# A change to a kernel

A Trainium2 kernel in Tile for eight cores. Each change is traced through the code before it is run; then its result is given, and at the end why.

## The inputs

From the reference program:

~~~python
D_MODEL = 2048
BATCH = 1
SEQ = 512
DEPTH = 1
CTX_LEN = 256
GRID_W = 64
N_MIXERS = 2
N_HEADS = 16
HEAD_DIM = D_MODEL // N_HEADS
WIN_ROWS = 8
WIN_COLS = 16
Q_COLS = 16
K_COLS = Q_COLS + WIN_COLS
POOL_WINDOWS = (2, 4, 8, 16)
N_POOL_GROUPS = len(POOL_WINDOWS)
POOL_GROUP = D_MODEL // N_POOL_GROUPS
D_FF = -(-8 * D_MODEL // (3 * 256)) * 256
N_ADA = 6
LN_EPS = 1e-5
DN_ALPHA = (2 * DEPTH) ** 0.25
DN_BETA = (8 * DEPTH) ** -0.25
N_NA_LAYERS = len([i for i in range(DEPTH) if i % N_MIXERS == 0])
N_POOL_LAYERS = DEPTH - N_NA_LAYERS
kernel_name = "hybrid_natten_pool_deepnorm_dit"
_drawn_inputs = setup_float32
def setup_float32(seed: int = 0) -> dict:
    key = jax.random.key(0)
    ks = jax.random.split(key, 20)
    f32 = jnp.float32
    def nrm(k, shape, s):
        return jax.random.normal(k, shape, f32) * s
    v_scale = jnp.concatenate([jnp.ones((2 * D_MODEL,), f32), jnp.full((D_MODEL,), DN_BETA, f32)])
    return {
        "x": nrm(ks[0], (BATCH, SEQ, D_MODEL), 1.0),
        "c": nrm(ks[1], (BATCH, D_MODEL), 1.0),
        "ctx": nrm(ks[2], (BATCH, CTX_LEN, D_MODEL), 1.0),
        "c_ctx": nrm(ks[3], (D_MODEL,), 1.0),
        "ada_w": nrm(ks[4], (DEPTH, D_MODEL, N_ADA * D_MODEL), 0.5 * D_MODEL ** -0.5),
        "ada_b": nrm(ks[5], (DEPTH, N_ADA * D_MODEL), 0.02),
        "ln_mix_g": 1.0 + nrm(ks[6], (DEPTH, D_MODEL), 0.02),
        "ln_mix_b": nrm(ks[7], (DEPTH, D_MODEL), 0.02),
        "ln_ffn_g": 1.0 + nrm(ks[8], (DEPTH, D_MODEL), 0.02),
        "ln_ffn_b": nrm(ks[9], (DEPTH, D_MODEL), 0.02),
        "na_w_qkv": nrm(ks[10], (N_NA_LAYERS, D_MODEL, 3 * D_MODEL), D_MODEL ** -0.5) * v_scale,
        "na_w_o": nrm(ks[11], (N_NA_LAYERS, D_MODEL, D_MODEL), DN_BETA * D_MODEL ** -0.5),
        "na_rpb": nrm(ks[12], (N_NA_LAYERS, N_HEADS, 2 * WIN_ROWS - 1, 2 * WIN_COLS - 1), 0.1),
        "pool_w": nrm(ks[13], (N_POOL_LAYERS, N_POOL_GROUPS, POOL_GROUP, POOL_GROUP), DN_BETA * POOL_GROUP ** -0.5),
        "pool_scale": 1.0 + nrm(ks[14], (N_POOL_LAYERS, D_MODEL), 0.05),
        "ffn_w_in": nrm(ks[15], (DEPTH, D_MODEL, 2 * D_FF), D_MODEL ** -0.5),
        "ffn_w_out": nrm(ks[16], (DEPTH, D_FF, D_MODEL), DN_BETA * D_FF ** -0.5),
    }
def setup_float32(seed=0):
    import zlib
    import numpy as np
    out = dict(_drawn_inputs(seed))
    spreads = {}
    factors = {'ctx': 7.255,
     'c_ctx': 3.069,
     'ada_b': 6.55,
     'ln_mix_g': 2.779,
     'ln_mix_b': 2.808,
     'ln_ffn_g': 23.764,
     'ln_ffn_b': 22.959,
     'na_rpb': 200.0}
    for name, (base, spread) in spreads.items():
        noise = np.random.default_rng([zlib.crc32(name.encode()), seed]).standard_normal(out[name].shape)
        drawn = base * np.exp(spread * noise) if base else spread * noise
        out[name] = __import__('jax').numpy.asarray(drawn.astype(out[name].dtype))
    for name, factor in factors.items():
        out[name] = (out[name] * factor).astype(out[name].dtype)
    return out
def setup_inputs():
    return {k: jnp.asarray(v).astype(jnp.bfloat16) for k, v in setup_float32(0).items()}
~~~

## The kernel

This version passes the check below.

~~~python
from contextlib import ExitStack
import concourse.bass as bass
from concourse import mybir
AXES = ("core_a", "core_b", "hbm")
GROUPS = [list(range(8))]
BF = mybir.dt.bfloat16
F32 = mybir.dt.float32
ACTF = mybir.ActivationFunctionType
ALU = mybir.AluOpType
ENG = mybir.EngineType
AX = mybir.AxisListType
ALPHA = 2.0 ** 0.25
EPS = 1e-5
NEG = -1e30
D = 2048
KT = 16
FF = 704
NWARM = 3
def input_shard_spec():
    return {
        "ctx": (None, None, AXES),
        "na_rpb": (None, AXES, None, None),
        "na_w_o": (None, None, AXES),
        "ffn_w_out": (None, AXES, None),
    }
def kernel(tc, ins, outs):
    nc = tc.nc
    out = outs[0]
    with ExitStack() as st:
        pp = st.enter_context(tc.sbuf_pool(name="persist", bufs=1))
        ps = st.enter_context(tc.psum_pool(name="psum", bufs=1))
        dp = st.enter_context(tc.tile_pool(name="dram", bufs=1, space=bass.MemoryType.DRAM))
        est = ExitStack()
        ep = est.enter_context(tc.sbuf_pool(name="early", bufs=1))
        def bank(shape, dt=F32, name="bk"):
            return ps.tile(shape, dt, tag="b", bufs=6, name=name)
        def abank(shape, dt=F32, name="ab"):
            return ps.tile(shape, dt, tag="a", bufs=2, name=name)
        st.enter_context(tc.manual_schedule(engines={ENG.PE, ENG.SP, ENG.Activation, ENG.DVE}))
        pid = nc.sync.partition_id()
        trig = []
        def behind(ins_, op, reason, cls=mybir.DependencyClass.NoSync):
            tc.add_manual_dep(ins_, op.ins.name, mybir.DependencyInfo(cls, mybir.DependencyReason.DATA), reason=reason)
        def xchg(dst, src, stream, after=None, **kw):
            with tc.collective(replica_groups=GROUPS, shared_outs=[dst], sems=1, stream=stream) as cc_:
                if after is not None:
                    behind(cc_.barrier_signals[0], after, "ready signal behind an urgent send")
                (recv,) = cc_.sems
                inc = cc_.remote_dma_broadcast_einops(dst, src, remote_sem=recv, **kw)
                trig.append(cc_.last_trigger)
                cc_.wait_inc(recv, inc, acquire=[dst])
        onesf = pp.tile([128, 128], F32, name="onesf")
        ident = pp.tile([128, 128], BF, name="ident")
        rep16 = pp.tile([16, 128], BF, name="rep16")
        blkq = pp.tile([128, 128], F32, name="blkq")
        ones_row = pp.tile([1, 128], BF, name="ones_row")
        epsc = pp.tile([128, 2], F32, name="epsc")
        neghalf = pp.tile([128, 1], F32, name="neghalf")
        pad = pp.tile([16, 2, 64], BF, name="pad")
        rpb = pp.tile([16, 2, 31], BF, name="rpb")
        mk16 = pp.tile([16, 3, 32], BF, name="mk16")
        c_sb = pp.tile([128, 2, 16], BF, name="c_sb")
        cs = ep.tile([128, 2, 256], BF, name="cs")
        nc.scalar.dma_start(out=cs[:], in_=ins["ctx"][0].rearrange("(t p) d -> p t d", p=128))
        nc.scalar.dma_start(out=c_sb[:, 0, :], in_=ins["c"][0].rearrange("(p t) -> p t", t=16))
        nc.scalar.dma_start(out=c_sb[:, 1, :], in_=ins["c_ctx"].rearrange("(p t) -> p t", t=16))
        nc.gpsimd.memset(rpb[:], 0.0)
        nc.gpsimd.memset(pad[:], 0.0)
        nc.gpsimd.memset(ones_row[:], 1.0)
        nc.gpsimd.memset(onesf[:], 1.0)
        nc.gpsimd.affine_select(out=ident[:], in_=onesf[:], pattern=[[1, 128]], compare_op=ALU.is_equal,
                                fill=0.0, base=0, channel_multiplier=-1)
        nc.gpsimd.affine_select(out=rep16[:], in_=onesf[0:16, :], pattern=[[0, 8], [1, 16]], compare_op=ALU.is_equal,
                                fill=0.0, base=0, channel_multiplier=-1)
        nc.gpsimd.memset(blkq[:], 1.0 / D)
        nc.gpsimd.affine_select(out=blkq[:], in_=blkq[:], pattern=[[-8, 16], [0, 8]], compare_op=ALU.is_ge,
                                fill=0.0, base=0, channel_multiplier=1)
        nc.gpsimd.affine_select(out=blkq[:], in_=blkq[:], pattern=[[8, 16], [0, 8]], compare_op=ALU.is_ge,
                                fill=0.0, base=7, channel_multiplier=-1)
        nc.gpsimd.memset(neghalf[:], -0.5)
        nc.gpsimd.memset(epsc[:, 0:1], 0.0)
        nc.gpsimd.memset(epsc[:, 1:2], EPS)
        nc.gpsimd.memset(mk16[:], 0.0)
        for s, j in ((0, 0), (1, 1), (2, 3)):
            m = mk16[:, s, :]
            if j == 1:
                nc.gpsimd.affine_select(out=m, in_=m, pattern=[[1, 32]], compare_op=ALU.is_ge, fill=NEG,
                                        base=0, channel_multiplier=-1)
                nc.gpsimd.affine_select(out=m, in_=m, pattern=[[-1, 32]], compare_op=ALU.is_ge, fill=NEG,
                                        base=15, channel_multiplier=1)
            elif j == 0:
                nc.gpsimd.affine_select(out=m, in_=m, pattern=[[1, 32]], compare_op=ALU.is_ge, fill=NEG,
                                        base=8, channel_multiplier=-1)
                nc.gpsimd.affine_select(out=m[:, 16:32], in_=m[:, 16:32], pattern=[[-1, 16]], compare_op=ALU.is_ge,
                                        fill=NEG, base=7 - 16, channel_multiplier=1)
            else:
                nc.gpsimd.affine_select(out=m[:, 0:16], in_=m[:, 0:16], pattern=[[1, 16]], compare_op=ALU.is_ge,
                                        fill=NEG, base=-8, channel_multiplier=-1)
                nc.gpsimd.affine_select(out=m, in_=m, pattern=[[-1, 32]], compare_op=ALU.is_ge, fill=NEG,
                                        base=23, channel_multiplier=1)
        nc.scalar.dma_start(out=rpb[1:16], in_=ins["na_rpb"][0].rearrange("h d x -> d h x"))
        nc.gpsimd.tensor_copy(pad[:, :, 17:48], rpb[:, :, ::-1])
        adaw = ins["ada_w"][0].rearrange("(p t) (s c) -> p t s c", t=16, s=6)
        adab = ins["ada_b"].rearrange("o (s c) -> o s c", s=6)
        cols = bass.ds(pid * 256, 256)
        ada1 = []
        def load_ada1(i):
            for s in range(2):
                t = ep.tile([128, 4, 256], BF, tag="ada", bufs=12, name="ada1")
                if i < 3:
                    nc.sync.dma_start(out=t[:], in_=adaw[:, 4 * i:4 * i + 4, s, cols])
                ada1.append(t)
            if i == 3:
                for u in range(2):
                    for s in range(2):
                        nc.sync.dma_start(out=ada1[6 + s][:, 2 * u:2 * u + 2],
                                          in_=adaw[:, 12 + 2 * u:14 + 2 * u, s, cols])
        xs = ep.tile([128, 4, 256], BF, name="xs")
        abrow = pp.tile([1, 2, 256], BF, name="abrow")
        accz = pp.tile([128, 4, 256], BF, name="accz")
        nc.gpsimd.memset(accz[:], 0.0)
        load_ada1(0)
        nc.sync.dma_start(out=xs[:], in_=ins["x"][0].rearrange("(t p) d -> p t d", p=128)[:, :, cols])
        load_ada1(1)
        load_ada1(2)
        nc.sync.dma_start(out=abrow[:], in_=adab[:, 0:2, cols])
        load_ada1(3)
        wq_d = ins["na_w_qkv"][0].rearrange("(k p) (s c) -> k p s c", p=128, s=3)
        wqkv = ep.tile([128, KT, 3, 256], BF, name="wqkv")
        KORD = [2 * R + i for i in range(2) for R in range(8)]
        wload = [nc.sync.dma_start(out=wqkv[:, kt], in_=wq_d[kt, :, :, cols]) for kt in KORD[:10]]
        scr = dp.tile([2, 16, 64], BF, name="scr")
        th = pp.tile([128, 2, 16], F32, name="th")
        nc.scalar.activation(th[:], c_sb[:], ACTF.Tanh, scale=0.5)
        nc.scalar.dma_start(out=scr[:].rearrange("h d x -> d h x"), in_=pad[:])
        bt = pp.tile([128, 2, 512], BF, name="bt")
        sap = scr[:]
        for h in range(2):
            nc.sync.dma_start(out=bt[:, h], in_=bass.AP(sap.tensor, sap.offset + 1024 * h + 49,
                                                        [[64, 8], [1, 16], [1, 512]]))
        for kt in KORD[10:]:
            nc.sync.dma_start(out=wqkv[:, kt], in_=wq_d[kt, :, :, cols])
        sc = pp.tile([128, 16, 2], BF, name="sc")
        s1 = pp.tile([128, 2, 16], F32, name="s1")
        nc.vector.scalar_tensor_tensor(s1[:], th[:], 1.0, c_sb[:], ALU.add, ALU.mult)
        nc.vector.tensor_scalar(sc[:].rearrange("p t v -> p v t"), s1[:], 0.5, None, ALU.mult)
        scf = pp.tile([128, 16], F32, name="scf")
        nc.vector.tensor_scalar(scf[:], s1[:, 0], 0.5, None, ALU.mult)
        onesb = pp.tile([128, 128], BF, name="onesb")
        nc.gpsimd.memset(onesb[:], 1.0)
        scz = pp.tile([128, 16, 32], BF, name="scz")
        nc.gpsimd.memset(scz[:], 0.0)
        nc.vector.tensor_copy(scz[:, :, 0:1], sc[:, :, 0:1])
        pm = abank([128, 2, 2, 2], name="pm")
        pts = [bank([128, 768], BF, name=f"pt{i}") for i in range(2)]
        first = True
        for t in range(16):
            for s in range(2):
                for i in range(2):
                    nc.tensor.matmul(pm[:, s, i], ada1[2 * (t // 4) + s][:, t % 4, i * 128:(i + 1) * 128], sc[:, t, :],
                                     start=first, stop=False, skip_group_check=True)
                    first = False
            if t == 7:
                for i in range(2):
                    for q in range(4):
                        nc.tensor.transpose(pts[i][:, q * 128:(q + 1) * 128], xs[:, q, i * 128:(i + 1) * 128],
                                            ident[:])
        for s in range(2):
            for i in range(2):
                nc.tensor.matmul(pm[:, s, i], abrow[:, s, i * 128:(i + 1) * 128], ones_row[:, 0:2],
                                 start=False, stop=True, skip_group_check=True)
        hx = [ep.tile([128, 8, 512], BF, name=f"hx{i}") for i in range(2)]
        hxcb = pp.tile([128, 2, 2048], BF, tag="hxc", bufs=1, name="hxcb")
        hxc = [hxcb[:, i].rearrange("p (R c) -> p R c", R=8) for i in range(2)]
        hm = [ep.tile([128, 512], BF, name=f"hm{i}") for i in range(2)]
        hc = [ep.tile([128, 256], BF, name=f"hc{i}") for i in range(2)]
        def x_copy(i, half):
            ho = hm[i][:].rearrange("p (o r c) -> p r o c", o=8, r=8)
            pi = pts[i][:, 0:512].rearrange("p (r o c) -> p r o c", r=8, o=8)
            o = slice(4 * half, 4 * half + 4)
            (nc.scalar.copy if half else nc.vector.tensor_copy)(ho[:, :, o], pi[:, :, o])
        def x_send(i):
            x_copy(i, 0)
            x_copy(i, 1)
            xchg(hx[i][:], hm[i][:], "j2" if i else "j0", repeat="R p f -> S p R f")
        x_copy(0, 0)
        x_copy(0, 1)
        xchg(hx[0][:, :, 0:256], hm[0][:, 0:256], "j0", repeat="R p f -> S p R f")
        mods = pp.tile([128, 8], F32, name="mods")
        mod = pp.tile([128, 8, 8], F32, name="mod")
        nc.scalar.copy(mods[:, 0:4], pm[:, 0].rearrange("p i v -> p (i v)"))
        mop = nc.vector.tensor_scalar(mods[:, 4:8], pm[:, 1].rearrange("p i v -> p (i v)"), 1.0, None, ALU.add)
        tc.add_manual_dep(wload[2].ins, mop.ins.name,
                          mybir.DependencyInfo(mybir.DependencyClass.Sync, mybir.DependencyReason.DATA),
                          reason="weights behind the parameter gather")
        xchg(mod[:], mods[:], "j2", repeat="R p f -> S p R f")
        xchg(hx[0][:, :, 256:512], hm[0][:, 256:512], "j3", repeat="R p f -> S p R f")
        behind(trig[-1].ins, trig[-2], "second token half behind the parameter gather")
        for i in range(2):
            for q in range(2):
                nc.tensor.transpose(pts[i][:, 512 + q * 128:640 + q * 128], cs[:, q, i * 128:(i + 1) * 128], ident[:])
        def warm(n, rhs=None):
            pw = abank([128, 512], name="pw")
            rhs = wo[:, 0:2].rearrange("p t f -> p (t f)") if rhs is None else rhs
            for _ in range(n):
                nc.tensor.matmul(pw[:], ident[:], rhs, start=True, stop=True)
        pmk = abank([128, 96], name="pmk")
        nc.tensor.matmul(pmk[:], rep16[:], mk16[:].rearrange("c s k -> c (s k)"), start=True, stop=True)
        mk = pp.tile([128, 3, 32], BF, name="mk")
        nc.vector.tensor_copy(mk[:].rearrange("p s k -> p (s k)"), pmk[:])
        warm(NWARM, xs[:, 0:2].rearrange("p t f -> p (t f)"))
        def c_send(i):
            (nc.scalar.copy if i else nc.vector.tensor_copy)(hc[i][:], pts[i][:, 512:768])
            xchg(hxc[i], hc[i][:], "j3" if i else "j1", repeat="R p f -> S p R f")
        lnb = pp.tile([128, 4, 256], BF, name="lnb")
        ada2 = []
        for t in range(16):
            a = ep.tile([128, 4, 256], BF, tag="ada", bufs=12, name="ada2")
            nc.sync.dma_start(out=a[:, 0:3], in_=adaw[:, t, 2:5, cols])
            ada2.append(a)
            if t == 3:
                nc.sync.dma_start(out=accz[0:1], in_=adab[:, 2:6, cols])
            if t == 7:
                for i, n in enumerate(("ln_mix_g", "ln_mix_b", "ln_ffn_g", "ln_ffn_b")):
                    src = ins[n][0]
                    nc.sync.dma_start(out=lnb[:, i], in_=bass.AP(src.tensor, src.offset, [[0, 16], [256, 8], [1, 256]]))
        wo = pp.tile([128, KT, 256], BF, name="wo")
        for i in range(8):
            nc.sync.dma_start(out=wo[:, 2 * i:2 * i + 2],
                              in_=ins["na_w_o"][0].rearrange("(k p) c -> p k c", p=128)[:, 2 * i:2 * i + 2])
        xres = pp.tile([128, 4, 256], BF, name="xres")
        nc.sync.dma_start(out=xres[:], in_=ins["x"][0][bass.ds(pid * 64, 64), :].rearrange(
            "(j a) (q f) -> (a q) j f", j=4, q=8))
        win = pp.tile([128, KT, 2 * FF], BF, name="win")
        win_d = ins["ffn_w_in"][0].rearrange("(k p) (s c) -> k p s c", p=128, s=2)
        win_p = win_d.rearrange("k p s c -> p k s c")
        winl, gates = [], []
        for u in range(2):
            kt = 0
            while kt < KT:
                w = 2 if (u == 0 and kt < 12) or (u == 1 and kt >= 8) else 1
                k2 = slice(kt, kt + w)
                if u == 0 and kt in (4, 8):
                    gates.append(len(winl))
                winl.append(nc.sync.dma_start(out=win[:, k2, 352 * u:352 * u + 352],
                                              in_=win_p[:, k2, 0, bass.ds(pid * FF + 352 * u, 352)]))
                nc.sync.dma_start(out=win[:, k2, FF + 64 + 320 * u:FF + 384 + 320 * u],
                                  in_=win_p[:, k2, 1, bass.ds(pid * FF + 320 * u, 320)])
                kt += w
        for kt in range(0, KT, 4):
            nc.sync.dma_start(out=win[:, kt:kt + 4, FF:FF + 64], in_=win_d.rearrange("k p s c -> p k s c")[
                :, kt:kt + 4, 1, bass.ds(pid * FF + 640, 64)])
        pk = [bank([128, 512], name=f"pk{h}") for h in range(2)]
        pv = [bank([128, 2, 256], name=f"pv{g}") for g in range(2)]
        pkc = pvc = None
        def mods_of(kt, v):
            R, a = kt // 2, 2 * (kt % 2) + v
            return mod[:, R, a:a + 1], mod[:, R, 4 + a:5 + a]
        biast = pp.tile([128, 2, 3, 4, 64], BF, name="biast")
        def bias_tiles(after):
            OFF = (0, -8, -16)
            for h in range(2):
                btv = bt[:, h].rearrange("p (r x) -> p r x", x=64)
                for s in range(3):
                    for (slot, ok, n) in (((0, 0, 4),) if s != 1 else ((0, 3, 1), (1, 0, 3))):
                        x0 = 16 + OFF[s] + 8 * ok
                        for u in range(n):
                            op = nc.gpsimd.tensor_tensor(
                                out=biast[:, h, s, slot + u].rearrange("p (r c) -> p r c", c=8),
                                in0=btv[:, :, 63 - x0 - 8 * u:55 - x0 - 8 * u:-1],
                                in1=mk[:, s, 8 * (ok + u):8 * (ok + u) + 8].unsqueeze(1).to_broadcast([128, 8, 8]),
                                op=ALU.add)
                            for a_ in after:
                                tc.add_manual_dep(op.ins, a_.ins.name,
                                                  mybir.DependencyInfo(mybir.DependencyClass.NoSync,
                                                                       mybir.DependencyReason.DATA),
                                                  reason="bias tiles behind the gathers")
        NDV = 8
        acc = ep.tile([128, 768], F32, name="acc")
        accb = ep.tile([128, 768], BF, name="accb")
        def ada2_dve(t):
            w = ada2[t][:, 0:3].rearrange("p s c -> p (s c)")
            prev = acc[:] if t else accz[:, 0:3].rearrange("p s c -> p (s c)")
            nc.vector.scalar_tensor_tensor(acc[:], w, scf[:, t:t + 1], prev, ALU.mult, ALU.add)
        lna = pp.tile([128, 2, 256], F32, name="lna")
        kT = pp.tile([128, 2, 512], BF, name="kT")
        kcT = pp.tile([128, 2, 256], BF, name="kcT")
        V = pp.tile([128, 4, 256], BF, name="V")
        Vm = pp.tile([128, 2, 256], BF, name="Vm")
        Vc = pp.tile([128, 2, 256], BF, name="Vc")
        def k_main(n_, c0=0, c1=512):
            kt = KORD[n_]
            for h in range(2):
                nc.tensor.matmul(pk[h][:, c0:c1], wqkv[:, kt, 1, h * 128:(h + 1) * 128], hx[kt % 2][:, kt // 2, c0:c1],
                                 start=n_ == c0 == 0, stop=n_ == KT - 1, skip_group_check=True)
        def v_main(n_, gs=range(4)):
            kt = KORD[n_]
            for g in gs:
                nc.tensor.matmul(pv[g // 2][:, g % 2], hx[kt % 2][:, kt // 2, g * 128:(g + 1) * 128], wqkv[:, kt, 2],
                                 start=n_ == 0 and g % 2 == 0, stop=n_ == KT - 1, skip_group_check=True)
        def k_ctx(n_):
            kt = KORD[n_]
            for h in range(2):
                nc.tensor.matmul(pkc[:, h], wqkv[:, kt, 1, h * 128:(h + 1) * 128], hxc[kt % 2][:, kt // 2],
                                 start=n_ == 0 and h == 0, stop=n_ == KT - 1, skip_group_check=True)
        def v_ctx(n_):
            kt = KORD[n_]
            for g in range(2):
                nc.tensor.matmul(pvc[:, g], hxc[kt % 2][:, kt // 2, g * 128:(g + 1) * 128], wqkv[:, kt, 2],
                                 start=n_ == 0 and g == 0, stop=n_ == KT - 1, skip_group_check=True)
        def mod_x(n_, c0=0, c1=512):
            hx_k = hx[n_ // 8][:, n_ % 8, c0:c1]
            sh_, sc_ = mods_of(KORD[n_], 0)
            nc.vector.tensor_scalar(hx_k, hx_k, sc_, sh_, ALU.mult, ALU.add)
        def mod_c(n_):
            hc_k = hxc[n_ // 8][:, n_ % 8]
            sh_, sc_ = mods_of(KORD[n_], 1)
            nc.scalar.activation(hc_k, hc_k, ACTF.Identity, scale=sc_, bias=sh_)
        H0, H1 = range(8), range(8, 16)
        for n_ in H0:
            if n_ == 0:
                for c0 in (0, 256):
                    for m_ in (0, 1):
                        mod_x(m_, c0, c0 + 256)
                        k_main(m_, c0, c0 + 256)
                        v_main(m_, (c0 // 128, c0 // 128 + 1))
            elif n_ > 1:
                mod_x(n_)
                k_main(n_)
                v_main(n_)
            if n_ == 2:
                c_send(0)
            elif n_ == 3:
                x_send(1)
            elif n_ == 5:
                c_send(1)
                del pts[:]
                bias_tiles(trig[-2:])
        pkc = bank([128, 2, 256], name="pkc")
        pvc = bank([128, 2, 256], name="pvc")
        for n_ in H0:
            mod_c(n_)
            k_ctx(n_)
            v_ctx(n_)
        for n_ in H1:
            mod_x(n_)
        for n_ in H1:
            mod_c(n_)
        for t in range(5):
            ada2_dve(t)
        for n_ in H1:
            k_main(n_)
        for n_ in H1:
            k_ctx(n_)
        nc.scalar.copy(kT[:, 0], pk[0][:])
        nc.scalar.copy(kT[:, 1], pk[1][:])
        nc.scalar.copy(kcT[:], pkc[:])
        def v_done(g):
            (nc.vector.tensor_copy if g else nc.scalar.copy)(V[:, 2 * g:2 * g + 2], pv[g][:])
        def vm_copies():
            nc.gpsimd.tensor_copy(Vm[0:64, 0], V[0:64, 2])
            nc.gpsimd.tensor_copy(Vm[64:128, 0], V[64:128, 0])
            nc.gpsimd.tensor_copy(Vm[0:64, 1], V[0:64, 3])
            nc.gpsimd.tensor_copy(Vm[64:128, 1], V[64:128, 1])
        nc.scalar.mul(lna[:], lnb[:, 0:2], ALPHA)
        qT = pp.tile([128, 2, 512], BF, name="qT")
        SCL = 128.0 ** -0.5
        pqs = {}
        def q_unit(hf, h, u):
            if u == 0:
                pqs[hf, h] = (bank if hf else abank)([128, 256], name="pq")
            pq = pqs[hf, h]
            for n_ in range(4 * u, 4 * u + 4):
                kt = KORD[n_]
                nc.tensor.matmul(pq[:], wqkv[:, kt, 0, h * 128:(h + 1) * 128],
                                 hx[kt % 2][:, kt // 2, hf * 256:(hf + 1) * 256], start=n_ == 0, stop=n_ == KT - 1)
            if u == 3 and not hf:
                q_ev(hf, h)
        def q_ev(hf, h):
            pq = pqs.pop((hf, h))
            for jj in range(2):
                j = 2 * hf + jj
                qo = qT[:, h, j * 128:(j + 1) * 128].rearrange("p (r o c) -> p o r c", r=8, o=2)
                qi = pq[:, jj * 128:(jj + 1) * 128].rearrange("p (o r c) -> p o r c", r=8, o=2)
                nc.scalar.mul(qo, qi[:, :, ::-1], SCL)
        def q_head(hf, h):
            for u in range(4):
                q_unit(hf, h, u)
        oTs = [pp.tile([128, 2, 128], BF, name=f"oTs{j}") for j in range(4)]
        ST = {}
        def bias_of(j, h):
            return biast[:, h, (0, 1, 1, 2)[j]].rearrange("p o x -> p (o x)")
        def att_s(j, h, post=True, bk=None):
            s = (bk or bank)([128, 512], name="sc_ps")
            qv = qT[:, h, j * 128:(j + 1) * 128]
            ko = kT[:, h].rearrange("p (o x) -> p o x", o=8)
            nc.tensor.matmul(s[:, 256:512], qv, kcT[:, h], start=True, stop=True)
            if j in (0, 3):
                o0 = 0 if j == 0 else 4
                nc.tensor.matmul(s[:, 0:256], qv, ko[:, o0:o0 + 4], start=True, stop=j > 1)
            else:
                o0 = 1 if j == 1 else 3
                nc.tensor.matmul(s[:, 0:64], qv, ko[:, o0 + 3], start=True, stop=False)
                nc.tensor.matmul(s[:, 64:256], qv, ko[:, o0:o0 + 3], start=False, stop=j > 1)
            if j < 2:
                nc.tensor.matmul(s[:, 0:256], ident[:], bias_of(j, h), start=False, stop=True)
            ST[j, h] = s
            if post:
                att_p(j, h)
        def att_p(j, h):
            s = ST[j, h]
            if j > 1:
                nc.vector.tensor_tensor(out=s[:, 0:256], in0=s[:, 0:256], in1=bias_of(j, h), op=ALU.add)
            nm = pp.tile([128, 1], F32, tag="nm", bufs=4, name="nm")
            nc.vector.tensor_reduce(nm[:], s[:], AX.X, ALU.max, negate=True)
            P = pp.tile([128, 512], BF, tag="P", bufs=4, name="P")
            rs = pp.tile([128, 1], F32, tag="rs", bufs=4, name="rs")
            nc.scalar.activation(P[:], s[:], ACTF.Exp, bias=nm[:], accum_out=rs[:])
            ST[j, h] = (P, rs)
        def att_n(j, h):
            P, rs = ST[j, h]
            ri = pp.tile([128, 1], F32, tag="ri", bufs=4, name="ri")
            nc.vector.reciprocal(ri[:], rs[:])
            nc.vector.tensor_scalar(P[:], P[:], ri[:], None, ALU.mult)
        def att_t(j, h, dve=False):
            P, rs = ST[j, h]
            pt = bank([128, 512], BF, name="ptp")
            for t in range(4):
                nc.tensor.transpose(pt[:, t * 128:(t + 1) * 128], P[:, t * 128:(t + 1) * 128], ident[:])
            PT = pp.tile([128, 512], BF, tag="PT", bufs=2, name="PT")
            (nc.vector.tensor_copy if dve else nc.scalar.copy)(PT[:], pt[:])
            ST[j, h] = PT
        def att_o(j, h):
            PT = ST.pop((j, h))
            hs = slice(h * 128, (h + 1) * 128)
            tl = [(V[:, 0, hs], V[:, 1, hs]), (Vm[:, 0, hs], V[:, 1, hs]), (Vm[:, 1, hs], V[:, 2, hs]),
                  (V[:, 2, hs], V[:, 3, hs])][j]
            po = bank([128, 128], name="po")
            vs = [tl[0], tl[1], Vc[:, 0, hs], Vc[:, 1, hs]]
            for t in range(4):
                nc.tensor.matmul(po[:], vs[t], PT[:, t * 128:(t + 1) * 128], start=t == 0, stop=t == 3)
            op = nc.vector.tensor_copy(oTs[j][:, h].rearrange("p (r x) -> p r x", r=8),
                                       po[:].rearrange("p (r x) -> p r x", r=8)[:, ::-1])
            if h == 1 and j == 0:
                behind(winl[gates[0]].ins, op, "weights behind the attention exchange", mybir.DependencyClass.Sync)
        psm = [None, None]
        def ada2_cols(i):
            w = (512, 256)[i]
            psm[i] = abank([128, w], name=f"a2c{i}")
            for t0 in (8, 12):
                for g in range(4):
                    wt = ada2[t0 + g][:, 0:3].rearrange("p s c -> p (s c)")[:, 512 * i:512 * i + w]
                    nc.tensor.matmul(psm[i][32 * g:32 * g + 32], scz[:, t0 + g], wt, start=t0 == 8, stop=t0 == 12)
        def ada2_sum(i):
            w = (512, 256)[i]
            nc.vector.tensor_tensor(accb[:, 512 * i:512 * i + w], psm[i][:], acc[:, 512 * i:512 * i + w], ALU.add)
        def ada2_end(i):
            w = (512, 256)[i]
            psm[i] = abank([128, w], name=f"a2{i}")
            nc.tensor.matmul(psm[i][:], onesb[:], accb[:, 512 * i:512 * i + w], start=True, stop=True)
        def g2_make():
            pc = abank([128, 256], name="g2c")
            for t0 in range(0, 16, 4):
                for g in range(4):
                    nc.tensor.matmul(pc[32 * g:32 * g + 32], scz[:, t0 + g], adag[:, t0 + g], start=t0 == 0,
                                     stop=t0 == 12)
            ag = lp.tile([128, 256], BF, name="ag")
            nc.vector.tensor_tensor(ag[:], pc[:], accz[:, 3], ALU.add)
            return ag
        def g2_end(ag):
            p2 = abank([128, 256], name="g2p")
            nc.tensor.matmul(p2[:], onesb[:], ag[:], start=True, stop=True)
            nc.scalar.copy(g2s[:], p2[:])
            g2_send()
        a2r = pp.tile([128, 2, 256], F32, name="a2r")
        g1r = pp.tile([128, 256], F32, name="g1r")
        g2r = pp.tile([128, 8, 256], BF, name="g2r")
        A2 = pp.tile([128, 256], F32, name="A2")
        B2 = pp.tile([128, 256], F32, name="B2")
        g2s = pp.tile([128, 256], BF, name="g2s")
        def g2_send():
            xchg(g2r[:], g2s[:], "j0", trig_h2, repeat="R p f -> S p R f")
        a2s = pp.tile([16, 2, 256], F32, name="a2s")
        def ada2_ev():
            nc.vector.tensor_copy(a2s[:, 0], psm[0][0:16, 256:512])
            nc.vector.tensor_scalar(a2s[:, 1], psm[1][0:16, 0:256], 1.0, None, ALU.add)
        def ada2_send():
            xchg(a2r[:], a2s[:], "j2", repeat="R a s f -> S (a R) s f")
        def ln_mods(i):
            if i == 0:
                nc.vector.tensor_tensor(A2[:], lnb[:, 0], a2r[:, 1], ALU.mult)
                nc.vector.tensor_tensor(B2[:], lnb[:, 1], a2r[:, 1], ALU.mult)
            else:
                nc.vector.tensor_tensor(B2[:], B2[:], a2r[:, 0], ALU.add)
        oTr, ysd = {}, {}
        yrec = [pp.tile([128, 2, 256], BF, name=f"yr{i}") for i in range(2)]
        def gather_o(j):
            oTr[j] = pp.tile([128, 8, 256], BF, tag="oTr", bufs=2, name="oTr")
            xchg(oTr[j][:], oTs[j][:].rearrange("p h t -> p (h t)"), f"j{j}", trig_h2 if j > 1 else None,
                 repeat="R p f -> S p R f")
        pys = {}
        YST = ("j3", "j0", "j2", "j3")
        HST = ("j1", "j2", "j2", "j3")
        def wo_mm(j, k0=0, k1=KT):
            py = pys.get(j) or bank([128, 256], name="py")
            for k in range(k0, k1):
                nc.tensor.matmul(py[:], oTr[j][:, k // 2, (k % 2) * 128:(k % 2 + 1) * 128], wo[:, k], start=k == 0,
                                 stop=k == KT - 1)
            pys[j] = py
        def wo_ev(j):
            py = pys.pop(j)
            ysd[j] = pp.tile([128, 256], BF, tag="ysd", bufs=2, name="ysd")
            op = nc.vector.tensor_tensor(ysd[j][:], py[:], g1r[:], ALU.mult)
            if j == 0:
                behind(winl[gates[1]].ins, op, "weights behind the first partial sums", mybir.DependencyClass.Sync)
            xchg(yrec[j // 2][:, j % 2], ysd[j][:], YST[j], trig_h2 if j > 1 else None, rearrange="R (S a) f -> S (a R) f")
        A = [(0, 0), (0, 1), (1, 0), (1, 1)]
        B = [(2, 0), (2, 1), (3, 0), (3, 1)]
        q_head(0, 0)
        q_head(0, 1)
        for jh in A:
            att_s(*jh, post=False, bk=abank if jh == A[3] else None)
        for jh in A[:3]:
            att_p(*jh)
        att_n(*A[0])
        att_p(*A[3])
        att_n(*A[1])
        for n_ in H1:
            v_main(n_, (0, 1))
        v_done(0)
        for n_ in range(8, 12):
            v_ctx(n_)
        ada2_dve(5)
        att_t(*A[0])
        att_n(*A[2])
        att_n(*A[3])
        for n_ in range(12, 16):
            v_ctx(n_)
        nc.scalar.copy(Vc[:], pvc[:])
        att_t(*A[1], dve=True)
        for n_ in range(8, 10):
            v_main(n_, (2, 3))
        att_o(*A[0])
        att_o(*A[1])
        gather_o(0)
        ada2_dve(6)
        ada2_dve(7)
        for n_ in range(10, 16):
            v_main(n_, (2, 3))
        v_done(1)
        vm_copies()
        att_t(*A[2])
        ada2_cols(0)
        ada2_sum(0)
        att_t(*A[3])
        ada2_cols(1)
        ada2_sum(1)
        att_o(*A[2])
        att_o(*A[3])
        gather_o(1)
        ada2_end(0)
        ada2_end(1)
        nc.scalar.copy(g1r[:], psm[0][:, 0:256])
        ada2_ev()
        wo_mm(0)
        wo_ev(0)
        ada2_send()
        q_unit(1, 0, 0)
        LN = {}
        def ln_in(key, y_ap, res, alpha, part=0, parts=1, sq_dve=False):
            if part == 0:
                stt = pp.tile([128, parts, 2], F32, tag=f"lns{parts}", bufs=2, name="lns")
                t = pp.tile([128, 256], F32, tag="lnt", bufs=2, name="lnt")
                LN[key] = (t, stt)
            t, stt = LN[key]
            w = 256 // parts
            cs_ = slice(part * w, (part + 1) * w)
            sq = pp.tile([128, w], BF, tag=f"lnq{w}", bufs=1, name="lnq")
            nc.vector.scalar_tensor_tensor(t[:, cs_], res[:, cs_], alpha, y_ap, ALU.mult, ALU.add,
                                           accum_out=stt[:, part, 0:1])
            if sq_dve:
                nc.vector.scalar_tensor_tensor(sq[:], t[:, cs_], 1.0, t[:, cs_], ALU.mult, ALU.mult,
                                               accum_out=stt[:, part, 1:2])
            else:
                nc.scalar.activation(sq[:], t[:, cs_], ACTF.Square, accum_out=stt[:, part, 1:2])
        def ln_stat(key):
            t, stt = LN[key]
            parts = stt.shape[1]
            pst = abank([128, 2], name="pst")
            for i in range(parts):
                nc.tensor.matmul(pst[:], blkq[:], stt[:, i], start=i == 0, stop=i == parts - 1)
            mv = pp.tile([128, 2], F32, tag="lnm", bufs=2, name="lnm")
            nc.vector.scalar_tensor_tensor(mv[:], pst[:], 1.0, epsc[:], ALU.mult, ALU.add)
            ve = pp.tile([128, 1], F32, tag="lnve", bufs=2, name="lnve")
            nc.vector.scalar_tensor_tensor(ve[:], mv[:, 0:1], mv[:, 0:1], mv[:, 1:2], ALU.mult, ALU.subtract,
                                           reverse1=True)
            rstd = pp.tile([128, 1], F32, tag="lnr", bufs=2, name="lnr")
            nc.gpsimd.tensor_tensor(out=rstd[:], in0=ve[:], in1=neghalf[:], op=ALU.pow)
            LN[key] = (t, mv, rstd)
        def ln_u(key, g):
            t, mv, rstd = LN[key]
            u = pp.tile([128, 256], F32, tag="lnu", bufs=2, name="lnu")
            nc.vector.scalar_tensor_tensor(u[:], t[:], mv[:, 0:1], g, ALU.subtract, ALU.mult)
            return u
        def ln_out(key, dst, g, b, u=None):
            rstd = LN[key][2]
            u = ln_u(key, g) if u is None else u
            return nc.vector.scalar_tensor_tensor(dst, u[:], rstd[:], b, ALU.mult, ALU.add)
        h2b = {}
        h2r = [pp.tile([128, 2, 8, 2, 8, 16], BF, tag="hxc", bufs=1, name="h2r0"), None]
        def ln1_a(j):
            hf, jj = j // 2, j % 2
            ln_in(("m", j), yrec[hf][:, jj], xres[:, j], ALPHA, sq_dve=j == 0)
        def ln1_b(j):
            ln_stat(("m", j))
        us = {}
        def ln1_u(j):
            us[j] = ln_u(("m", j), A2[:])
        def ln1_c(j):
            h2b[j] = pp.tile([128, 1, 256], BF, tag="h2b", bufs=2, name="h2b")
            ln_out(("m", j), h2b[j][:, 0], A2[:], B2[:], us.pop(j, None))
        def ln1_d(j):
            hf, jj = j // 2, j % 2
            pt = abank([128, 2, 128], BF, name="pth")
            for i in range(2):
                nc.tensor.transpose(pt[:, i], h2b[j][:, 0, i * 128:(i + 1) * 128], ident[:])
            hs = pp.tile([128, 2, 8, 16], BF, tag="hs", bufs=2, name="hs")
            nc.scalar.copy(hs[:].rearrange("p i q a -> p i a q"), pt[:].rearrange("p i (a q) -> p i a q", q=8))
            xchg(h2r[hf][:, jj].rearrange("p R i q a -> p R (i q a)"), hs[:].rearrange("p i q a -> p (i q a)"),
                 HST[j], trig_h2 if j > 1 else trig[-1], repeat="R p f -> S p R f")
        def ln1_e(j):
            hf, jj = j // 2, j % 2
            ln_out(("m", j), x1a[hf][:, jj], lna[:, 0], lna[:, 1])
        ln1_a(0)
        ln_mods(0)
        wo_mm(1)
        ln1_b(0)
        ln1_u(0)
        wo_ev(1)
        ln_mods(1)
        q_unit(1, 0, 1)
        q_unit(1, 0, 2)
        q_unit(1, 0, 3)
        q_ev(1, 0)
        q_unit(1, 1, 0)
        ln1_c(0)
        ln1_d(0)
        q_unit(1, 1, 1)
        ln1_a(1)
        q_unit(1, 1, 2)
        q_unit(1, 1, 3)
        ln1_b(1)
        ln1_u(1)
        ln1_c(1)
        q_ev(1, 1)
        est.close()
        for k in (0, 2, 1, 3):
            att_s(*B[k], post=False)
        lp = st.enter_context(tc.sbuf_pool(name="late", bufs=1, reuse_waits="tile"))
        wout = lp.tile([128, 5, D], BF, name="wout")
        wout5 = lp.tile([128, D // 2], BF, name="wout5")
        adag = lp.tile([128, 16, 256], BF, name="adag")
        for t0 in range(0, 16, 4):
            nc.sync.dma_start(out=adag[:, t0:t0 + 4], in_=adaw[:, t0:t0 + 4, 5, cols])
        wout_d = ins["ffn_w_out"][0]
        for m in range(5):
            for s in range(4):
                nc.sync.dma_start(out=wout[:, m, s * 512:(s + 1) * 512],
                                  in_=wout_d[m * 128:m * 128 + 128, s * 512:(s + 1) * 512])
        for s in range(2):
            nc.sync.dma_start(out=wout5[64 * s:64 * s + 64, :], in_=wout_d[640:FF, 1024 * s:1024 * s + 1024])
        x1a = [lp.tile([128, 2, 256], F32, name=f"x1{i}") for i in range(2)]
        h2r[1] = lp.tile([128, 2, 8, 2, 8, 16], BF, name="h2r1")
        aT = [lp.tile([128, 6, 2, 8, 16], BF, name=f"aT{i}") for i in range(2)]
        pgs = {}
        def ffn_mm(hf, m, t0, tn, ss=range(2)):
            if (hf, m) not in pgs:
                pgs[hf, m] = bank([128, 2, 256], name="pg")
            pg = pgs[hf, m]
            for s in ss if m < 5 else (0,):
                c0 = ((0, FF + 64)[s] + m * 128) if m < 5 else 640
                for kt in range(KT):
                    nc.tensor.matmul(pg[:, s, 128 * t0:128 * (t0 + tn)], win[:, kt, c0:c0 + 128],
                                     h2r[hf][:, t0:t0 + tn, :, kt % 2, kt // 2], start=kt == 0, stop=kt == KT - 1)
        def ffn_act(hf, m):
            pg = pgs.pop((hf, m))
            sg = lp.tile([128, 256], F32, tag="sg", bufs=2, name="sg")
            r0 = 0 if m < 5 else 64
            nc.scalar.activation(sg[r0:128], pg[0:128 - r0, 0], ACTF.Silu)
            for h in (slice(0, 128),) if m < 5 else (slice(64, 128), slice(0, 64)):
                nc.vector.tensor_tensor(aT[hf][h, m].rearrange("p j R a -> p (j R a)"), sg[r0:128],
                                        pg[:, 1] if m < 5 else pg[64:128, 0], ALU.mult)
        def ffn_in(hf, m):
            ffn_mm(hf, m, 0, 2)
            ffn_act(hf, m)
        y2r, fins = {}, {}
        pos_ = []
        def half_tile(hf, jj, pos, rhs, qs=None):
            for i in range(2):
                r = slice(64 * i, 64 * i + 64)
                if pos[i] is not None:
                    nc.tensor.matmul(pos[i], aT[hf][r, 5, jj].rearrange("p R a -> p (R a)"),
                                     rhs[r, qs[i]] if qs else rhs[r], start=True, stop=False)
        def full_tiles(hf, jj, po, rhs):
            for m in range(5):
                nc.tensor.matmul(po, aT[hf][:, m, jj].rearrange("p R a -> p (R a)"), rhs(m), start=False, stop=m == 4)
        def ffn_out(j, half):
            hf, jj = j // 2, j % 2
            if half == 0:
                y2s[j] = lp.tile([128, 8, 256], BF, tag="y2", bufs=2, name="y2")
            y2 = y2s[j]
            if half == 0:
                pos_[:] = [[bank([128, 512], name="po2") for _ in range(2)] for _ in range(2)]
                for k in range(2):
                    half_tile(hf, jj, [p[:] for p in pos_[k]], wout5[:, 512 * k:512 * k + 512])
            pos = pos_[half]
            for i in range(2):
                c0 = 1024 * i + 512 * half
                full_tiles(hf, jj, pos[i][:], lambda m: wout[:, m, c0:c0 + 512])
                nc.vector.tensor_tensor(y2[:].rearrange("p q f -> p (q f)")[:, c0:c0 + 512], pos[i][:],
                                        g2r[:].rearrange("p q f -> p (q f)")[:, c0:c0 + 512], ALU.mult)
            if half:
                y2r[j] = lp.tile([128, 8, 256], BF, tag="rc", bufs=2, name="rc")
                xchg(y2r[j][:], y2[:], f"j{j}", trig_h2, rearrange="R (S a) q f -> S (a q) R f")
        def ffn_out_c(j, fh, qg):
            hf, jj = j // 2, j % 2
            if fh == qg == 0:
                y2s[j] = lp.tile([128, 2, 8, 128], BF, tag="y2", bufs=2, name="y2")
                y2r[j] = lp.tile([128, 2, 8, 128], BF, tag="rc", bufs=2, name="rc")
                w5 = wout5[:].rearrange("p (q f) -> p q f", q=4)
                del pos_[:]
                for k in range(2):
                    f5 = slice(128 * k, 128 * k + 128)
                    pos_.append([bank([128, 4, 128], name="po2") for _ in range(2)])
                    if (j, k) == (3, 1):
                        pos_[1][1:] = [(pos_[1][1][:, 0:2], bank([128, 2, 128], name="po2")[:])]
                        half_tile(hf, jj, [pos_[1][0][:], pos_[1][1][0]], w5[:, :, f5], (slice(0, 4), slice(0, 2)))
                        half_tile(hf, jj, [None, pos_[1][1][1]], w5[:, :, f5], (None, slice(2, 4)))
                    else:
                        half_tile(hf, jj, [p[:] for p in pos_[k]], w5[:, :, f5])
            fs = slice(128 * fh, 128 * fh + 128)
            po = pos_[fh][qg]
            for i, p in enumerate(po if isinstance(po, tuple) else (po[:],)):
                w = p.shape[1]
                q_ = slice(4 * qg + i * w, 4 * qg + i * w + w)
                full_tiles(hf, jj, p, lambda m: wout[:, m].rearrange("p (q f) -> p q f", q=8)[:, q_, fs])
                nc.vector.tensor_tensor(y2s[j][:, fh, q_], p, g2r[:, q_, fs], ALU.mult)
            if qg:
                xchg(y2r[j][:, fh], y2s[j][:, fh], RS[j, fh], rearrange="R (S a) q f -> S (a q) R f")
        y2s = {}
        RS = {(2, 0): "j3", (2, 1): "j2", (3, 0): "j1", (3, 1): "j3"}
        oview = out[0].rearrange("(R j a) (q f) -> j (a q) R f", R=8, j=4, q=8)
        def fin_a(j):
            hf, jj = j // 2, j % 2
            pr = lp.tile([128, 256], F32, tag="prs", bufs=1, name="prs")
            nc.vector.tensor_reduce(pr[:], y2r[j][:].rearrange("p R f -> p f R"), AX.X, ALU.add)
            ln_in(("f", j), pr[:], x1a[hf][:, jj], 1.0)
        def fin_c(j, fh, on_pe):
            hf, jj = j // 2, j % 2
            if on_pe:
                pr = bank([128, 128], name="pr")
                for R in range(8):
                    nc.tensor.matmul(pr[:], ident[:], y2r[j][:, fh, R], start=R == 0, stop=R == 7)
            else:
                pr = lp.tile([128, 128], F32, tag="prs", bufs=1, name="prc")
                nc.vector.tensor_reduce(pr[:], y2r[j][:, fh].rearrange("p R f -> p f R"), AX.X, ALU.add)
            ln_in(("f", j), pr[:], x1a[hf][:, jj], 1.0, fh, 2, on_pe)
        def fin_b(j, streams, stat=True):
            if stat:
                ln_stat(("f", j))
            ob = lp.tile([128, 256], BF, tag="ob", bufs=2, name="ob")
            obop = ln_out(("f", j), ob[:], lnb[:, 2], lnb[:, 3])
            fin = lp.tile([128, 8, 256], BF, tag="fin", bufs=2, name="fin")
            n = 128 // len(streams)
            fins[j] = [obop]
            for i, st_ in enumerate(streams):
                xchg(fin[i * n:i * n + n], ob[i * n:i * n + n], st_, repeat="R p f -> S p R f")
                if j < 2:
                    fins[j].append(nc.sync.dma_start(out=oview[j], in_=fin[:]))
            if j >= 2:
                for i in range(2):
                    fins[j].append(nc.sync.dma_start(out=oview[j][64 * i:64 * i + 64], in_=fin[64 * i:64 * i + 64]))
        ffn_mm(0, 0, 0, 1, (0,))
        ln1_d(1)
        trig_h2 = trig[-1]
        att_p(*B[0])
        att_p(*B[1])
        att_n(*B[0])
        att_p(*B[2])
        att_n(*B[1])
        att_p(*B[3])
        att_n(*B[2])
        ffn_mm(0, 0, 0, 1, (1,))
        ffn_mm(0, 1, 0, 1)
        att_n(*B[3])
        ffn_mm(0, 0, 1, 1)
        ffn_act(0, 0)
        att_t(*B[0])
        att_t(*B[1])
        ffn_mm(0, 1, 1, 1)
        ffn_act(0, 1)
        att_o(*B[0])
        att_o(*B[1])
        gather_o(2)
        att_t(*B[2])
        att_t(*B[3])
        ffn_in(0, 2)
        att_o(*B[2])
        att_o(*B[3])
        gather_o(3)
        ln1_e(0)
        ln1_e(1)
        ffn_in(0, 3)
        for j in (2, 3):
            wo_mm(j)
            wo_ev(j)
        ln1_a(2)
        ag = g2_make()
        ffn_in(0, 5)
        ln1_b(2)
        ln1_c(2)
        ln1_a(3)
        g2_end(ag)
        ffn_in(0, 4)
        ffn_out(0, 0)
        ln1_d(2)
        ln1_b(3)
        ln1_c(3)
        ffn_out(0, 1)
        ln1_d(3)
        ln1_e(2)
        ln1_e(3)
        ffn_out(1, 0)
        ffn_out(1, 1)
        ffn_in(1, 0)
        ffn_in(1, 1)
        fin_a(0)
        ffn_in(1, 2)
        fin_b(0, ("j0",))
        fin_a(1)
        ffn_in(1, 3)
        ffn_in(1, 5)
        fin_b(1, ("j1",))
        ffn_in(1, 4)
        for fh in range(2):
            for qg in range(2):
                ffn_out_c(2, fh, qg)
        fin_c(2, 0, False)
        ffn_out_c(3, 0, 0)
        pr21 = lp.tile([128, 128], F32, tag="prs2", bufs=1, name="pr21")
        def red21(i):
            c = slice(64 * i, 64 * i + 64)
            nc.vector.tensor_reduce(pr21[:, c], y2r[2][:, 1, :, c].rearrange("p R f -> p f R"), AX.X, ALU.add)
        red21(0)
        ffn_out_c(3, 0, 1)
        red21(1)
        ln_in(("f", 2), pr21[:], x1a[1][:, 0], 1.0, 1, 2)
        ffn_out_c(3, 1, 0)
        ffn_out_c(3, 1, 1)
        ln_stat(("f", 2))
        fin_b(2, ("j0", "j2"), False)
        fin_c(3, 0, True)
        fin_c(3, 1, True)
        fin_b(3, ("j1", "j3"))
        behind(fins[2][2].ins, fins[3][0], "store behind the last gather", mybir.DependencyClass.Sync)
~~~

## The check

Each version is built for the chip and then run in the instruction-level simulator with its race detector on. The run must end, and the outputs must be finite and agree with the reference within bounds. A version can fail by a data race, a semaphore race, a deadlock, NaN or inf, wrong values, a read of memory that it has not written, or a refusal by the build. The simulator fills memory that was never written with NaN and refuses most reads of bytes that still belong to an earlier tile. Tile gives a tile its slot at its first write; tiles of one tag take their slots in the order in which the code first writes them, while other ready work may be reordered; a deadlock over slots is found when the kernel is built.

## Change 1, to the kernel above

~~~diff
--- before.py
+++ after.py
@@ -79,7 +79,7 @@
                                 fill=0.0, base=7, channel_multiplier=-1)
         nc.gpsimd.memset(neghalf[:], -0.5)
         nc.gpsimd.memset(epsc[:, 0:1], 0.0)
-        nc.gpsimd.memset(epsc[:, 1:2], EPS)
+        nc.gpsimd.memset(epsc[:, 1:2], 256.0 * EPS)
         nc.gpsimd.memset(mk16[:], 0.0)
         for s, j in ((0, 0), (1, 1), (2, 3)):
             m = mk16[:, s, :]
@@ -537,13 +537,13 @@
         for n_ in range(12, 16):
             v_ctx(n_)
         nc.scalar.copy(Vc[:], pvc[:])
+        ada2_dve(6)
         att_t(*A[1], dve=True)
         for n_ in range(8, 10):
             v_main(n_, (2, 3))
         att_o(*A[0])
         att_o(*A[1])
         gather_o(0)
-        ada2_dve(6)
         ada2_dve(7)
         for n_ in range(10, 16):
             v_main(n_, (2, 3))
@@ -587,10 +587,10 @@
             t, stt = LN[key]
             parts = stt.shape[1]
             pst = abank([128, 2], name="pst")
+            nc.tensor.matmul(pst[:], blkq[:], epsc[:], start=True, stop=False)
             for i in range(parts):
-                nc.tensor.matmul(pst[:], blkq[:], stt[:, i], start=i == 0, stop=i == parts - 1)
-            mv = pp.tile([128, 2], F32, tag="lnm", bufs=2, name="lnm")
-            nc.vector.scalar_tensor_tensor(mv[:], pst[:], 1.0, epsc[:], ALU.mult, ALU.add)
+                nc.tensor.matmul(pst[:], blkq[:], stt[:, i], start=False, stop=i == parts - 1)
+            mv = pst
             ve = pp.tile([128, 1], F32, tag="lnve", bufs=2, name="lnve")
             nc.vector.scalar_tensor_tensor(ve[:], mv[:, 0:1], mv[:, 0:1], mv[:, 1:2], ALU.mult, ALU.subtract,
                                            reverse1=True)
~~~

### Trace

1. Hunks in order.
   - Hunk 1: `epsc[:, 1:2]` (SBUF, [128,2] F32) goes from EPS to 256·EPS.
   - Hunk 2: `ada2_dve(6)` moves ahead of `att_t(*A[1], dve=True)`. It touches `acc`, `ada2[6]`, `scf` and the DVE order.
   - Hunk 3: `ln_stat` gains an opening matmul `blkq` × `epsc` into `pst`. The `stt` matmuls take `start=False`. The SBUF tile `mv` (tag lnm, bufs=2) is gone, and `mv = pst` names a PSUM tile of tag "a", bufs=2.

2. Does the new constant give EPS? `blkq` holds 1/2048 on 8×8 blocks: the two selects keep 0 ≤ p−8g ≤ 7. The matmul sums 8 partitions, so 8·256·EPS/2048 = EPS in column 1, and 0 in column 0. `epsc` has no other reader once the old `mv` line is gone. Both halves are written by gpsimd memsets long before the first `ln_stat`. The value is right.

3. Is the accumulation group sound? With parts=1, the `epsc` matmul has start=True, then `stt[:, 0]` has start=False, stop=True. With parts=2, the flags run start, middle, stop. All write the same [128,2] region, and every operand is F32 in SBUF. The opening matmul clears the bank's written-bits and the rest add. This closes.

4. Moved `ada2_dve(6)`: does it keep the `acc` chain? The order is `ada2_dve(5)`, then 6, then 7, still in that order on DVE. `ada2[6]` is the 15th tile of tag "ada" (8 from ada1, then index 6 of ada2). With 12 bufs it needs an early slot, used by ada1 tiles whose readers are the first PE matmuls. Its load carries no gate on attention; the gated loads are `winl[gates[..]]`, issued later on SP. No cycle arises here.

5. Operands of `ve`: `scalar_tensor_tensor(ve[:], mv[:, 0:1], mv[:, 0:1], mv[:, 1:2], ...)`. With `mv = pst`, in0 and in1 are both PSUM tensors; the scalar is a pointer and does not count. The Trainium skill's PSUM page allows a VectorE instruction one PSUM tensor input, and says the chip reads a second as zeros without an error. On the chip, E[x²]+eps would then be 0, so ve = −mean², and the power −0.5 of a negative number is NaN. This is a real fault. Whether the builder refuses it is not shown in the printed lines.

6. How long does `pst` now live? `LN[key] = (t, mv, rstd)` keeps it, and `ln_u` reads `mv[:, 0:1]`. For j=0 the readers are `ve`, `ln1_u(0)`, and also `ln1_e(0)`, whose `ln_out` has u=None and so calls `ln_u` again. `ln1_e(0)` stands far below, after `gather_o(3)`. The same holds for j=1 through `ln1_e(1)`.

7. Run tag "a" by hand from `ln1_b(0)`. Earlier abanks (`psm`, the hf=0 `pq`) have had their last reads by then.
   - pst0 takes one slot, held until `ln1_e(0)`.
   - `q_unit(1, ...)` takes `bank`, not `abank`.
   - `ln1_d(0)`: pth0 takes the other slot, freed by the ScalarE copy into `hs`.
   - `ln1_b(1)`: pst1 takes that freed slot, held until `ln1_e(1)`.
   - `ln1_d(1)`: pth1 is the next first write, and both slots are held. It must wait for a slot's final DVE reader, at the earliest `ln1_e(0)`.

8. Can `ln1_e(0)` come before pth1's transposes? PE and DVE are both listed in `tc.manual_schedule(engines={...})`, so each keeps code order. On DVE, `ln1_e(0)` is behind `att_n`, the products of `ffn_act(0, 0)`, and the `att_o(*B[..])` copies. Those copies need `po` matmuls, and `ffn_act` needs the `ffn_mm(0, 0, 1, 1)` matmuls. In PE order all of these follow the transposes of `ln1_d(1)`. So PE waits at pth1 for DVE, while DVE waits for PE work queued after pth1: a cycle. `h2r[0]`'s second half also comes from `ln1_d(1)`, which ties the ffn matmuls to it again.

9. Did the old text avoid this? The old `mv` sat in SBUF with two lnm slots: mv0 and mv1 were held until `ln1_e(0)` and `ln1_e(1)`, and mv2 is first written in `ln1_b(2)`, after both. `pst` was freed by the old copy at once. The removed copy was what released the bank.

10. Later tiles: pst2 and pst3 are likewise held until `ln1_e(2)` and `ln1_e(3)`, with `pth` of `ln1_d(3)` in between, so the shape repeats. The fin path reads `mv` once, directly after `ln_stat`, and is harmless.

11. Weighing: there are two faults. The two-PSUM-input read spoils values if execution is reached, or is refused if the builder checks it. The slot cycle is certain on every allowed order and is found when the kernel is built, before any value is computed. The forecast is a deadlock over tag "a", with a refusal over the PSUM operands as the alternative.

Verdict before the run: it deadlocks (chance of passing: 3 in 100).

### Result

The version deadlocked.

~~~text
concourse.bass_interp.DeadlockException: Deadlock detected!
Tile pth_1099 (needed by I-1100, InstMatmult from kernel.py::626) is waiting for a slot of tag 'a' of pool 'psum' (bufs=2); all of that tag's slots are held by pst_1017, pst_954.
If the tiles on a line above must be live at the same time, raise bufs= for their tag or give some of them another tag.
~~~

## Why change 1 failed

Another version passed the same check. Against the failing version (the hunks that bear on the fault; 3 others are left out):

~~~diff
--- before.py
+++ after.py
@@ -587,16 +592,31 @@
             t, stt = LN[key]
             parts = stt.shape[1]
             pst = abank([128, 2], name="pst")
-            nc.tensor.matmul(pst[:], blkq[:], epsc[:], start=True, stop=False)
             for i in range(parts):
-                nc.tensor.matmul(pst[:], blkq[:], stt[:, i], start=False, stop=i == parts - 1)
-            mv = pst
+                nc.tensor.matmul(pst[:], blkq[:], stt[:, i, 0:2], start=i == 0, stop=i == parts - 1)
+            mv = pp.tile([128, 2], F32, tag="lnm", bufs=2, name="lnm")
+            nc.vector.scalar_tensor_tensor(mv[:], pst[:], 1.0, epsc[:, 0:2], ALU.mult, ALU.add)
             ve = pp.tile([128, 1], F32, tag="lnve", bufs=2, name="lnve")
             nc.vector.scalar_tensor_tensor(ve[:], mv[:, 0:1], mv[:, 0:1], mv[:, 1:2], ALU.mult, ALU.subtract,
                                            reverse1=True)
             rstd = pp.tile([128, 1], F32, tag="lnr", bufs=2, name="lnr")
             nc.gpsimd.tensor_tensor(out=rstd[:], in0=ve[:], in1=neghalf[:], op=ALU.pow)
             LN[key] = (t, mv, rstd)
+        def ln_stat_fast(key, part):
+            t, stt = LN[key][0:2]
+            if part == 0:
+                LN[key] = (t, stt, abank([128, 3], name="pst"))
+            pst = LN[key][2]
+            if part == 0:
+                nc.tensor.matmul(pst[:], blkq[:], epsk[:], start=True, stop=False)
+            nc.tensor.matmul(pst[:], blkq[:], stt[:, part], start=False, stop=part == 1)
+            if part == 1:
+                ve = pp.tile([128, 1], F32, tag="lnve", bufs=2, name="lnve")
+                nc.vector.tensor_scalar(out=ve[:], in0=pst[:, 0:1], scalar1=pst[:, 2:3], scalar2=pst[:, 1:2],
+                                        op0=ALU.mult, op1=ALU.add)
+                rstd = pp.tile([128, 1], F32, tag="lnr", bufs=2, name="lnr")
+                nc.gpsimd.tensor_tensor(out=rstd[:], in0=ve[:], in1=neghalf[:], op=ALU.pow)
+                LN[key] = (t, pst, rstd)
         def ln_u(key, g):
             t, mv, rstd = LN[key]
             u = pp.tile([128, 256], F32, tag="lnu", bufs=2, name="lnu")
@@ -860,6 +880,8 @@
         ln_stat(("f", 2))
         fin_b(2, ("j0", "j2"), False)
         fin_c(3, 0, True)
+        ln_stat_fast(("f", 3), 0)
         fin_c(3, 1, True)
-        fin_b(3, ("j1", "j3"))
+        ln_stat_fast(("f", 3), 1)
+        fin_b(3, ("j1", "j3"), False)
         behind(fins[2][2].ins, fins[3][0], "store behind the last gather", mybir.DependencyClass.Sync)
~~~

The message reports that `pth_1099`, the destination of a matmul-class instruction, finds both slots of tag `a` held by `pst_954` and `pst_1017`. These are likely the tiles of `ln1_b(0)` and `ln1_b(1)`, and the waiter is likely the transpose target in `ln1_d(1)`.

The cause is `mv = pst`, stored by `LN[key] = (t, mv, rstd)`. `ln_u` reads `mv[:, 0:1]`, and `ln1_e(0)` calls it again through `ln_out`. The PSUM tile therefore lives until `ln1_e(0)`. Tag `a` has `bufs=2`: pst0, pth0 (released by the ScalarE copy into `hs`), then pst1 in pth0's slot. Both are now held when pth1 needs one.

PE and DVE keep code order under `manual_schedule`. On DVE, `ln1_e(0)` comes after the `ffn_act(0, 0)` product and the `att_o(*B[0])` copy. Each of them needs matmuls that stand behind pth1 on PE: `ffn_mm(0, 0, 1, 1)` and those of `att_o(*B[0])`. PE waits for DVE and DVE waits for PE. This rule comes from the code and the message.

The repair restores the SBUF `mv` of tag `lnm` and its `scalar_tensor_tensor` from `pst`, so each bank is free after one read. It cures the cycle. A PSUM tile is kept as `mv` only in `ln_stat_fast`, called for `("f", 3)`, after which no further tile of tag `a` is written.

On a chip. The build stops while the instructions are being ordered, so no program exists and nothing reaches a chip.

The trace in hindsight. The forecast was right. Steps 6 to 8 decided it, and the message names the tag, `bufs=2` and two `pst` holders, as step 7 counted.

Step 10 is false in "The fin path reads `mv` once": `ve` reads it in three operands and `ln_u` once more. Its finding that the path is harmless stands, since the last reader of each fin statistic, `ln_u` in its own `fin_b`, comes before the next tile of tag `a`. Step 10 is also false in "so the shape repeats", if that means the cycle. The `pth` of `ln1_d(3)` does find both slots held by pst2 and pst3, but the DVE work ahead of `ln1_e(2)` ends with the products of `ffn_out(0, 1)`, whose matmuls come before that `pth` on PE, so DVE can reach `ln1_e(2)` and free a slot.

Step 5's second fault, two PSUM tensor inputs in the `ve` instruction, was not run, because the build stopped first; whether the builder would refuse it stays open. The passing version lacks it: `mv` is SBUF again, and `ln_stat_fast` uses one PSUM tensor with two pointer scalars, which the Trainium skill's PSUM page does not count.

To carry over. When a change replaces an SBUF copy of a PSUM result by the PSUM tile itself, follow every later reader through stored references, and count that tag's slots against the first writes that come before the last such reader in each engine's fixed order.
